# A change to a kernel

A Trainium2 kernel in Tile. Each change is traced through the code before it is run; then its result is given, and at the end why.

## The inputs

From the reference program:

~~~python
D_MODEL = 2048
BATCH = 1
SEQ = 256
DEPTH = 1
N_ATT_HEADS = 8
HEAD_DIM = 128
ATT_WIDTH = N_ATT_HEADS * HEAD_DIM
MOBA_BLOCK = 256
MOBA_TOPK = 3
Q_CHUNK = 128
N_SGU_GROUPS = 8
SGU_GROUP_DIM = 128
SGU_WIDTH = N_SGU_GROUPS * SGU_GROUP_DIM
SGU_CHUNK = 128
IN_SPLITS = (ATT_WIDTH, ATT_WIDTH, ATT_WIDTH, ATT_WIDTH,
             SGU_WIDTH, SGU_WIDTH, SGU_WIDTH,
             D_MODEL, D_MODEL)
IN_WIDTH = 4 * ATT_WIDTH + 3 * SGU_WIDTH + 2 * D_MODEL
EPS = 1e-6
NEG_INF = -1e30
kernel_name = "hybrid_moba_gmlp_gated_layer"
_drawn_inputs = setup_inputs
def setup_inputs(seed: int = 0) -> dict:
    key = jax.random.key(seed)
    ks = jax.random.split(key, 12)
    f32 = jnp.float32
    x = jax.random.normal(ks[0], (BATCH, SEQ, D_MODEL), f32)
    norm_g = 1.0 + 0.02 * jax.random.normal(ks[1], (DEPTH, D_MODEL), f32)
    w_in = jax.random.normal(ks[2], (DEPTH, D_MODEL, IN_WIDTH), f32) * D_MODEL ** -0.5
    q_norm_g = 1.0 + 0.02 * jax.random.normal(ks[3], (DEPTH, HEAD_DIM), f32)
    k_norm_g = 1.0 + 0.02 * jax.random.normal(ks[4], (DEPTH, HEAD_DIM), f32)
    sgu_norm_g = 1.0 + 0.02 * jax.random.normal(ks[5], (DEPTH, SGU_GROUP_DIM), f32)
    w_spatial = jax.random.normal(ks[6], (DEPTH, N_SGU_GROUPS, SGU_CHUNK, SGU_CHUNK), f32) * SGU_CHUNK ** -0.5
    b_spatial = 1.0 + 0.1 * jax.random.normal(ks[7], (DEPTH, N_SGU_GROUPS, SGU_CHUNK), f32)
    w_proj_a = jax.random.normal(ks[8], (DEPTH, ATT_WIDTH, D_MODEL), f32) * ATT_WIDTH ** -0.5
    w_proj_b = jax.random.normal(ks[9], (DEPTH, SGU_WIDTH, D_MODEL), f32) * SGU_WIDTH ** -0.5
    w_out = jax.random.normal(ks[10], (DEPTH, D_MODEL, D_MODEL), f32) * D_MODEL ** -0.5
    return {"x": x, "norm_g": norm_g, "w_in": w_in, "q_norm_g": q_norm_g,
            "k_norm_g": k_norm_g, "sgu_norm_g": sgu_norm_g, "w_spatial": w_spatial,
            "b_spatial": b_spatial, "w_proj_a": w_proj_a, "w_proj_b": w_proj_b,
            "w_out": w_out}
def setup_inputs(seed=0):
    import zlib
    import numpy as np
    out = dict(_drawn_inputs(seed))
    spreads = {}
    factors = {'norm_g': 6.342, 'q_norm_g': 8.0, 'k_norm_g': 8.0, 'sgu_norm_g': 8.0, 'b_spatial': 2.845}
    for name, (base, spread) in spreads.items():
        noise = np.random.default_rng([zlib.crc32(name.encode()), seed]).standard_normal(out[name].shape)
        drawn = base * np.exp(spread * noise) if base else spread * noise
        out[name] = __import__('jax').numpy.asarray(drawn.astype(out[name].dtype))
    for name, factor in factors.items():
        out[name] = (out[name] * factor).astype(out[name].dtype)
    return out
~~~

## The kernel

This version passes the check below.

~~~python
from contextlib import ExitStack
import numpy as np
import concourse.bacc as bacc
import concourse.bass as bass
import concourse.tile as tile
from concourse import mybir
from concourse.bass_utils import run_bass_kernel_spmd
from concourse.masks import make_identity
from concourse._compat import with_exitstack
F32 = mybir.dt.float32
F32R = mybir.dt.float32r
BF16 = mybir.dt.bfloat16
U8 = mybir.dt.uint8
AF = mybir.ActivationFunctionType
ALU = mybir.AluOpType
AX = mybir.AxisListType
P = 128
S = 256
D = 2048
KT = D // P
H = 8
EPS = 1e-6
NEG_INF = -1e30
ATT_SCALE = P ** -0.5
WORDS = 2048
B = 512
COLS = {"q": 0, "k": 1024, "v": 2048, "za": 3072, "ub": 4096, "vb": 5120, "zb": 6144,
        "ga": 7168, "gb": 9216}
SK = (0, 1, 2, 3)
MIXED = (4, 5, 0, 1, 6, 2, 3, 7)
LATE = (5, 6, 0, 1, 2, 3, 4, 7)
GATE = (5, 0, 1, 6, 2, 3, 4, 7)
OUT = ((0, 1, 4, 2, 5, 3, 6, 7), (4, 0, 1, 5, 2, 3, 6, 7))
PLAIN = (0, 1, 2, 3, 4, 5, 6, 7)
GATE6 = (6, 0, 1, 2, 3, 4, 5, 7)
ORDER = {"vb": (4, 5, 6, 0, 1, 2, 3, 7)}
FIVE = ("g",)
SIX = ()
SCRATCH = ("vb", "ub", "zb", "g", "out")
NVEC = KT + 2 + H
def sevens(name, c):
    return SK + (4, 5)[:2 if name == "g" and c in SIX else name in FIVE]
def schedule():
    s = []
    def quad(name, c, order):
        s.extend(("quad", name, c, kp, n) for n, kp in enumerate(order))
    quad("q", 0, PLAIN)
    for name in ("k", "v", "za", "vb", "ub", "zb"):
        quad(name, 0, ORDER.get(name, MIXED))
    for c in range(4):
        quad("g", c, GATE6 if c in SIX else GATE)
        s.extend(("proj", "proj", c, q, q) for q in range(4))
    for c in range(2):
        quad("out", c, OUT[c])
    return s
@with_exitstack
def hybrid_layer_kernel(
    ctx: ExitStack,
    tc: tile.TileContext,
    w: bass.AP,
    xT: bass.AP,
    x: bass.AP,
    wsT: bass.AP,
    sg: bass.AP,
    out: bass.AP,
):
    nc = tc.nc
    G = schedule()
    NG = len(G)
    const = ctx.enter_context(tc.tile_pool(name="const", bufs=1))
    big = ctx.enter_context(tc.tile_pool(name="big", bufs=10))
    unit = ctx.enter_context(tc.tile_pool(name="unit", bufs=10))
    wpool = ctx.enter_context(tc.tile_pool(name="wpool", bufs=6))
    small = ctx.enter_context(tc.tile_pool(name="small", bufs=4))
    psum = ctx.enter_context(tc.tile_pool(name="psum", bufs=1, space=bass.MemoryType.PSUM))
    dram = ctx.enter_context(tc.tile_pool(name="dram", bufs=1, space=bass.MemoryType.DRAM))
    def slot(dtype, name):
        return big.tile([P, WORDS], dtype, tag="big", name=name)
    def u(name, dtype=F32):
        return unit.tile([P, B], dtype, tag="u", name=name)
    def bank(b, name):
        return psum.tile([P, B], F32, tag=f"b{b}", name=name)
    def f(ap):
        return ap.bitcast(F32)
    engines = (mybir.EngineType.SP, mybir.EngineType.Pool, mybir.EngineType.Activation, mybir.EngineType.DVE,
               mybir.EngineType.PE)
    ctx.enter_context(tc.manual_schedule(engines=set(engines)))
    raw, wh, wl, th, tl = {}, {}, {}, {}, {}
    pre = {}
    ring = [dram.tile([P, B], F32, tag=f"ring{n}", name=f"ring{n}") for n in range(10)]
    def strassen(i):
        if i >= NG or G[i][0] != "quad" or G[i][1] == G[0][1]:
            return False
        return G[i][3] in sevens(*G[i][1:3])
    def load_piece(i, a, b):
        nc.sync.dma_start(raw[i][:, a:b], w[i, :, a:b])
    def new_raw(i):
        raw[i] = wpool.tile([P, WORDS], F32, tag="raw", bufs=4, name=f"raw{i}")
    def pre_copy(i):
        if i < NG and strassen(i) and G[i][1] in SCRATCH:
            pre[i] = ring[len(pre) % len(ring)]
            nc.sync.dma_start(pre[i], w[i, :, 0:B])
    def pre_sum(i):
        if i in pre:
            nc.gpsimd.dma_start(pre[i], w[i, :, B:2 * B], accum_op=ALU.add)
    def load(i, pieces=1):
        if i >= NG:
            return
        new_raw(i)
        if i in pre:
            nc.sync.dma_start(raw[i][:, 0:B], pre[i])
            load_piece(i, B, WORDS)
            return
        n = WORDS // pieces
        for a in range(pieces):
            load_piece(i, a * n, (a + 1) * n)
    def halve(h, l, r):
        nc.scalar.copy(h, r)
        nc.vector.tensor_tensor(l, r, f(h), op=ALU.subtract)
    def split(i, pieces=1, js=None, mid=(), late=()):
        def run(hook):
            for fn, a in hook:
                fn(*a)
        if i >= NG:
            run(mid)
            run(late)
            return
        r = raw[i]
        if not strassen(i):
            if i not in wh:
                wh[i] = wpool.tile([P, WORDS], F32R, tag="wh", bufs=3, name=f"wh{i}")
                wl[i] = wpool.tile([P, WORDS], F32R, tag="wl", bufs=3, name=f"wl{i}")
            n = WORDS // pieces
            for j in js or range(pieces):
                sl = slice(j * n, (j + 1) * n)
                halve(wh[i][:, sl], wl[i][:, sl], r[:, sl])
            run(mid)
            run(late)
            return
        t = wpool.tile([P, 3 * B], F32, tag="t", bufs=1, name=f"t{i}")
        wh[i] = wpool.tile([P, WORDS], F32R, tag="wh", bufs=3, name=f"wh{i}")
        wl[i] = wpool.tile([P, WORDS], F32R, tag="wl", bufs=3, name=f"wl{i}")
        th[i] = wpool.tile([P, 3 * B], F32R, tag="th", bufs=3, name=f"th{i}")
        tl[i] = wpool.tile([P, 3 * B], F32R, tag="tl", bufs=2, name=f"tl{i}")
        T1, T2, T3 = (t[:, a * B:(a + 1) * B] for a in range(3))
        if i in pre:
            nc.scalar.copy(wh[i], r)
            run(mid)
        else:
            nc.scalar.copy(wh[i][:, B:], r[:, B:])
            run(mid)
            nc.vector.tensor_tensor(r[:, 0:B], r[:, 0:B], r[:, B:2 * B], op=ALU.add)
            nc.scalar.copy(wh[i][:, 0:B], r[:, 0:B])
        nc.vector.tensor_tensor(T2, r[:, 0:B], r[:, 2 * B:3 * B], op=ALU.add)
        nc.vector.tensor_tensor(T1, T2, r[:, B:2 * B], op=ALU.subtract)
        nc.vector.tensor_tensor(T3, T2, r[:, 3 * B:], op=ALU.add)
        nc.scalar.copy(th[i], t)
        run(late)
        nc.vector.tensor_tensor(wl[i], r, f(wh[i]), op=ALU.subtract)
        nc.vector.tensor_tensor(tl[i], t, f(th[i]), op=ALU.subtract)
    X = {}
    def heads(ap):
        return ap.rearrange("p (h d) -> p h d", d=P)
    xv = u("xv")
    vec0 = xv[:, 0:NVEC]
    vec = const.tile([P, NVEC], F32, name="vec")
    xt = [slot(F32, f"xt{i}").rearrange("p (k t) -> p k t", t=S) for i in range(2)]
    xh, xl = [], []
    def load_x(p0, p1):
        nc.sync.dma_start(xt[p0 // 8][:, p0 % 8:(p1 - 1) % 8 + 1, :],
                          xT[:, NVEC + p0 * S:NVEC + p1 * S].rearrange("p (k t) -> p k t", t=S))
    new_raw(0)
    nc.sync.dma_start(xv[:, 0:NVEC + S], xT[:, 0:NVEC + S])
    load_piece(0, 0, B)
    load_piece(0, B, 2 * B)
    load_x(1, 2)
    load_piece(0, 2 * B, WORDS)
    load_x(2, 4)
    load(1, pieces=2)
    load_x(4, 8)
    load(2, pieces=2)
    load_x(8, 10)
    load(3, pieces=2)
    load_x(10, 12)
    load_x(12, 16)
    xn = [slot(F32, f"xnat{m}") for m in range(2)]
    def load_nat():
        for m in range(2):
            nc.sync.dma_start(xn[m], x[m * P:(m + 1) * P, :])
    for i in range(2):
        xh.append(slot(F32R, f"xuh{i}").rearrange("p (k t) -> p k t", t=S))
        xl.append(slot(F32R, f"xul{i}").rearrange("p (k t) -> p k t", t=S))
    warm = unit.tile([P, B], BF16, tag="u", name="warm")
    nc.vector.memset(warm, 0.0)
    ps_w = bank(0, "ps_w")
    for _ in range(8):
        nc.tensor.matmul(ps_w, warm[:, 0:P], warm, start=True, stop=True)
    def split_x(kp, js=None):
        i, a = kp // 4, 2 * (kp % 4)
        for j in js or range(2):
            src = xv[:, NVEC:NVEC + S] if kp + j == 0 else xt[i][:, a + j, :]
            nc.scalar.activation(xt[i][:, a + j, :], src, AF.Copy, scale=vec0[:, 2 * kp + j:2 * kp + j + 1])
        sl = slice(a + js[0], a + js[0] + 1) if js else slice(a, a + 2)
        src = xt[i][:, sl, :]
        nc.scalar.copy(xh[i][:, sl, :], src)
        nc.vector.tensor_tensor(xl[i][:, sl, :], src, f(xh[i][:, sl, :]), op=ALU.subtract)
    ident = const.tile([P, P], F32, name="ident")
    make_identity(nc, ident)
    mhalf = const.tile([P, 8], F32, name="mhalf")
    nc.gpsimd.memset(mhalf[:, 0:4], -0.5)
    ninf = mhalf[:, 4:5]
    nc.gpsimd.memset(ninf, NEG_INF)
    tri_f = u("tri_f").rearrange("p (h t) -> p h t", t=P)
    nc.gpsimd.memset(tri_f, 1.0)
    nc.gpsimd.affine_select(out=tri_f, in_=tri_f, pattern=[[0, 4], [1, P]], base=0,
                            channel_multiplier=-1, compare_op=ALU.is_gt, fill=0.0)
    tri = const.tile([P, 4, P], U8, name="tri")
    nc.gpsimd.tensor_copy(tri, tri_f)
    gain = const.tile([P, P], F32, name="gain")
    def load_mix():
        X["ws"] = [u(f"ws{c}") for c in range(2)]
        for c in range(2):
            t = heads(X["ws"][c])
            nc.sync.dma_start(t, wsT[:, 4 * c:4 * c + 4, :])
        nc.sync.dma_start(gain, bass.AP(tensor=sg.tensor, offset=sg.offset, ap=[[0, P], [1, P]]))
    def causal_mix():
        for c in range(2):
            t = heads(X["ws"][c])
            nc.gpsimd.affine_select(out=t, in_=t, pattern=[[0, 4], [1, P]], base=0,
                                    channel_multiplier=-1, compare_op=ALU.is_ge, fill=0.0)
    rstd = const.tile([P, 2], F32, name="rstd")
    ssum = const.tile([P, 2], F32, name="ssum")
    def rsqrt(dst, src, n, count):
        ms = small.tile([P, 8], F32, tag="ms", name="ms")
        nc.vector.tensor_scalar(ms[:, :n], src, 1.0 / count, EPS, op0=ALU.mult, op1=ALU.add)
        nc.gpsimd.tensor_tensor(dst, ms[:, :n], mhalf[:, :n], op=ALU.pow)
    def stats():
        for m in range(2):
            nc.scalar.activation(xn[m], xn[m], AF.Square, accum_out=ssum[:, m:m + 1])
        rsqrt(rstd, ssum, 2, D)
    def spare(t):
        return t.rearrange("p (k h) t -> p k h t", h=2)[:, :, 0, P:]
    def forms_4():
        Fs = u("F4").rearrange("p (a k t) -> p a k t", a=4, t=P)
        four_forms(Fs, xt[1][:, 0:2, :])
        X["F4"] = Fs[:, :, 0]
    F5h, F5l = (const.tile([P, B], F32R, name=n).rearrange("p (a k t) -> p a k t", a=4, t=P) for n in ("F5h", "F5l"))
    def forms_5():
        Fs = u("F5").rearrange("p (a k t) -> p a k t", a=4, t=P)
        four_forms(Fs, xt[1][:, 2:4, :])
        nc.scalar.copy(F5h, Fs)
        nc.vector.tensor_tensor(F5l, Fs, f(F5h), op=ALU.subtract)
    def halves_4():
        nc.scalar.copy(spare(xh[0]), X["F4"])
        nc.vector.tensor_tensor(spare(xl[0]), X["F4"], f(spare(xh[0])), op=ALU.subtract)
    def forms(src, name):
        Fs = slot(F32, f"F{name}").rearrange("p (a k t) -> p a k t", a=4, t=P)
        four_forms(Fs, src)
        X["F", name] = Fs
    def four_forms(Fs, src):
        X4 = src.rearrange("p (k h) t -> p k h t", h=2)
        a11, a12, a21, a22 = X4[:, :, 0, 0:P], X4[:, :, 1, 0:P], X4[:, :, 0, P:], X4[:, :, 1, P:]
        F = [Fs[:, a] for a in range(4)]
        nc.vector.tensor_tensor(F[0], a22, a21, op=ALU.subtract)
        nc.vector.scalar_tensor_tensor(F[1], F[0], -1.0, a11, op0=ALU.mult, op1=ALU.subtract)
        nc.vector.tensor_tensor(F[2], a11, a21, op=ALU.subtract)
        nc.vector.tensor_tensor(F[3], a12, F[1], op=ALU.add)
    def halves_f(name):
        Fh = X["Fh", name] = slot(F32R, f"Fh{name}").rearrange("p (a k t) -> p a k t", a=4, t=P)
        Fl = X["Fl", name] = slot(F32R, f"Fl{name}").rearrange("p (a k t) -> p a k t", a=4, t=P)
        nc.scalar.copy(Fh, X["F", name])
        nc.vector.tensor_tensor(Fl, X["F", name], f(Fh), op=ALU.subtract)
    def three(acc, hi, lo, bh, bl, start, stop, first=False):
        order = ((lo, bh), (hi, bh), (hi, bl))
        if first:
            order = ((hi, bh), (lo, bh), (hi, bl))
        for n, (a, b) in enumerate(order):
            nc.tensor.matmul(acc, a, b, start=(start and n == 0), stop=(stop and n == 2))
    BLK = {"12": 0, "11": 1, "22": 2, "21": 3}
    def direct(L, hs, ls, i, kp, start, stop):
        t, a = kp // 4, 2 * (kp % 4)
        order = [(c, kh) for c in range(4) for kh in range(2)]
        if i == 0:
            order = [(c, kh) for kh in range(2) for col in (1, 0) for c in (col, 2 + col)]
        for c, kh in order:
            r, col = c // 2, c % 2
            hi = hs[t][:, a + kh, r * P:(r + 1) * P]
            lo = ls[t][:, a + kh, r * P:(r + 1) * P]
            o = BLK[f"{kh + 1}{col + 1}"] * B
            three(L[c], hi, lo, wh[i][:, o:o + B], wl[i][:, o:o + B], start[c == 3] and kh == 0, stop and kh == 1,
                  first=(i == 0))
    def seven(E, L, i, kp, first, last, started, hs, ls, Fh, Fl):
        a = 2 * (kp % 4)
        def A(kh, r):
            return hs[kp // 4][:, a + kh, r * P:(r + 1) * P], ls[kp // 4][:, a + kh, r * P:(r + 1) * P]
        def Fm(n):
            if G[i][1] != "out" and kp == 4:
                return spare(hs[0])[:, n], spare(ls[0])[:, n]
            if G[i][1] != "out" and kp == 5:
                return F5h[:, n, 0], F5l[:, n, 0]
            return Fh[:, n, kp % 4, :], Fl[:, n, kp % 4, :]
        def W(b):
            o = BLK[b] * B
            return wh[i][:, o:o + B], wl[i][:, o:o + B]
        def T(n):
            if n == 0:
                return W("12")
            return th[i][:, (n - 1) * B:n * B], tl[i][:, (n - 1) * B:n * B]
        for acc, (hi, lo), (bh, bl) in ((L[0], A(1, 0), W("21")), (L[1], Fm(3), W("22")), (E[0], A(0, 0), W("11")),
                                       (E[3], Fm(0), T(0)), (E[2], Fm(2), T(1)), (E[1], Fm(1), T(2)),
                                       (L[2], A(1, 1), T(3))):
            three(acc, hi, lo, bh, bl, first if any(acc is e for e in E) else not started, last and any(acc is e for e in E))
    def early(E, name, res=None):
        c11, h, c22, c12 = (u(f"{name}_{n}") for n in ("c11", "h", "c22", "c12"))
        nc.scalar.copy(c11, E[0])
        nc.vector.tensor_tensor(h, E[1], c11, op=ALU.add)
        nc.vector.tensor_tensor(c12, E[3], h, op=ALU.add)
        nc.vector.tensor_tensor(h, E[2], h, op=ALU.add)
        nc.vector.tensor_tensor(c22, E[3], h, op=ALU.add)
        if res:
            for t, r, op in ((c11, res[0], ALU.add), (c12, res[1], ALU.subtract), (h, res[2], ALU.add),
                             (c22, res[3], ALU.subtract)):
                nc.vector.tensor_tensor(t, t, r, op=op)
        return c11, c12, h, c22
    def final_one(L, e, j, sl=slice(0, B)):
        nc.vector.tensor_tensor(e[j][:, sl], L[j][:, sl], e[j][:, sl], op=ALU.subtract if j % 2 else ALU.add)
    def final(L, e):
        for j in range(4):
            final_one(L, e, j)
        c11, c12, h, c22 = e
        return [[c11, c12], [h, c22]]
    QUARTERS = ((0, 0), (1, 0), (0, 1), (1, 1))
    def squares(name, n):
        m, c = QUARTERS[n]
        C = X[name][m][c]
        ss = X["ss", name, n] = small.tile([P, 4], F32, tag="ss", bufs=8, name="ss")
        junk = u("junk")
        scale = rstd[:, m:m + 1] if name == "k" else 1.0
        for h in range(4):
            nc.scalar.activation(junk[:, h * P:(h + 1) * P], C[:, h * P:(h + 1) * P], AF.Square,
                                 scale=scale, accum_out=ss[:, h:h + 1])
    def root(name, n):
        X["rs", name, n] = small.tile([P, 4], F32, tag="rs", bufs=8, name="rs")
        rsqrt(X["rs", name, n], X["ss", name, n], 4, P)
    def norm(name, n):
        m, c = QUARTERS[n]
        C = X[name][m][c]
        rs = X["rs", name, n]
        if name == "k":
            nc.scalar.activation(rs, rs, AF.Copy, scale=rstd[:, m:m + 1])
        for h in range(4):
            sl = C[:, h * P:(h + 1) * P]
            nc.scalar.activation(sl, sl, AF.Copy, scale=rs[:, h:h + 1])
        if name == "vb":
            t = heads(C)
            nc.vector.tensor_tensor(t, t, gain[:, None, :].to_broadcast([P, 4, P]), op=ALU.mult)
    def func(name, fn):
        for m in range(2):
            for c in range(2):
                nc.scalar.activation(X[name][m][c], X[name][m][c], fn, scale=rstd[:, m:m + 1])
    def transpose4(b, src, name):
        ps = bank(b, name)
        for h in range(4):
            nc.tensor.transpose(ps[:, h * P:(h + 1) * P], src[:, h * P:(h + 1) * P], ident)
        return ps.rearrange("p (h t) -> p h t", t=P)
    def turn_qk(name, banks):
        dst = X[name + "T"] = slot(F32, name + "T").rearrange("p (h t) -> p h t", t=S)
        col = KT + (0 if name == "q" else 1)
        for n, (m, c) in enumerate(((0, 0), (1, 0), (0, 1), (1, 1))):
            ps = transpose4(banks[n], X[name][m][c], f"ps_{name}T{m}{c}")
            nc.scalar.activation(dst[:, 4 * c:4 * c + 4, m * P:(m + 1) * P], ps, AF.Copy, scale=vec[:, col:col + 1])
    def score(banks):
        X["S1"] = slot(F32, "S1").rearrange("p (h t) -> p h t", t=S)
        for hg in range(2):
            X["S0", hg] = u(f"S0{hg}").rearrange("p (h t) -> p h t", t=P)
        qT, kT = X["qT"], X["kT"]
        n = 0
        for hg in range(2):
            for c, b in ((0, 0), (1, 0), (1, 1)):
                ps = bank(banks[n % 4], f"ps_s{c}{hg}{b}")
                n += 1
                for h in range(4):
                    nc.tensor.matmul(ps[:, h * P:(h + 1) * P], qT[:, 4 * hg + h, c * P:(c + 1) * P],
                                     kT[:, 4 * hg + h, b * P:(b + 1) * P], start=True, stop=True)
                pv = ps.rearrange("p (h t) -> p h t", t=P)
                dst = X["S0", hg] if c == 0 else X["S1"][:, 4 * hg:4 * hg + 4, b * P:(b + 1) * P]
                nc.scalar.copy(dst, pv)
                if b == c:
                    nc.vector.copy_predicated(dst, tri, ninf[:, None, :].to_broadcast([P, 4, P]))
    def scores(hg, c):
        return X["S0", hg] if c == 0 else X["S1"][:, 4 * hg:4 * hg + 4, :]
    def soft_max(hg):
        for c in range(2):
            mx = small.tile([P, 4], F32, tag="mx", name="mx")
            nc.vector.reduce_max(mx, scores(hg, c), axis=AX.X)
            nm = X["nm", c, hg] = small.tile([P, 4], F32, tag="nm", name="nm")
            nc.vector.tensor_scalar_mul(nm, mx, -ATT_SCALE)
    def soft_exp(hg):
        for c in range(2):
            s = scores(hg, c)
            sm = X["sm", c, hg] = small.tile([P, 4], F32, tag="sm", name="sm")
            for h in range(4):
                nc.scalar.activation(s[:, h, :], s[:, h, :], AF.Exp, bias=X["nm", c, hg][:, h:h + 1],
                                     scale=ATT_SCALE, accum_out=sm[:, h:h + 1])
    def soft_sum(hg):
        for c in range(2):
            rc = X["rc", c, hg] = small.tile([P, 4], F32, tag="rc", bufs=4, name="rc")
            nc.vector.reciprocal(rc, X["sm", c, hg])
    def turn_p(hg, banks):
        pt = X["PT", hg] = slot(F32, f"PT{hg}")[:, 0:12 * P].rearrange("p (n h t) -> p n h t", n=3, t=P)
        for n, (c, b) in enumerate(((0, 0), (1, 0), (1, 1))):
            s = scores(hg, c)
            ps = bank(banks[n], f"ps_p{hg}{n}")
            for h in range(4):
                nc.tensor.transpose(ps[:, h * P:(h + 1) * P], s[:, h, b * P:(b + 1) * P], ident)
            nc.scalar.activation(pt[:, n], ps.rearrange("p (h t) -> p h t", t=P), AF.Copy, scale=rstd[:, b:b + 1])
    def attend(hg, banks):
        v, pt = X["v"], X["PT", hg]
        for c in range(2):
            ps = bank(banks[c], f"ps_a{hg}{c}")
            for h in range(4):
                sl = slice(h * P, (h + 1) * P)
                nc.tensor.matmul(ps[:, sl], pt[:, c, h, :], v[0][hg][:, sl], start=True, stop=(c == 0))
                if c == 1:
                    nc.tensor.matmul(ps[:, sl], pt[:, 2, h, :], v[1][hg][:, sl], start=False, stop=True)
            za = X["za"][c][hg]
            for h in range(4):
                sl = slice(h * P, (h + 1) * P)
                nc.scalar.activation(za[:, sl], za[:, sl], AF.Copy, scale=X["rc", c, hg][:, h:h + 1])
            with tc.high_priority():
                nc.vector.tensor_tensor(za, ps, za, op=ALU.mult)
    def mix(banks):
        for c in range(2):
            for m in range(2):
                vn = X["vb"][m][c]
                ps = bank(banks[2 * c + m], f"ps_m{c}{m}")
                for j in range(4):
                    sl = slice(j * P, (j + 1) * P)
                    nc.tensor.matmul(ps[:, sl], X["ws"][c][:, sl], vn[:, sl], start=True, stop=True)
                for j in range(4):
                    sl = slice(j * P, (j + 1) * P)
                    g = KT + 2 + 4 * c + j
                    nc.scalar.activation(vn[:, sl], ps[:, sl], AF.Identity, bias=vec[:, g:g + 1])
    def spatial():
        for m in range(2):
            for c in range(2):
                nc.vector.tensor_tensor(X["ub"][m][c], X["ub"][m][c], X["vb"][m][c], op=ALU.mult)
    def gate_b():
        for m in range(2):
            for c in range(2):
                nc.vector.tensor_tensor(X["zb"][m][c], X["zb"][m][c], X["ub"][m][c], op=ALU.mult)
    def halves(dst_h, dst_l, ps):
        nc.scalar.copy(dst_h, ps)
        nc.vector.tensor_tensor(dst_l, ps, f(dst_h), op=ALU.subtract)
    def turn_z(name, banks):
        X[name + "h"] = slot(F32R, name + "h").rearrange("p (k t) -> p k t", t=S)
        X[name + "l"] = slot(F32R, name + "l").rearrange("p (k t) -> p k t", t=S)
        for n, (m, c) in enumerate(((0, 0), (1, 0), (0, 1), (1, 1))):
            ps = transpose4(banks[n % len(banks)], X[name][m][c], f"ps_{name}{m}{c}")
            d = (slice(None), slice(4 * c, 4 * c + 4), slice(m * P, (m + 1) * P))
            halves(X[name + "h"][d], X[name + "l"][d], ps)
    def turn_m(c, banks):
        i = c % 2
        for a in ("mh", "ml") + (("mf",) if i == 0 else ()):
            if (a, i) not in X:
                X[a, i] = slot(F32 if a == "mf" else F32R, f"{a}{i}").rearrange("p (k t) -> p k t", t=S)
        for m in range(2):
            ps = transpose4(banks[m % len(banks)], X["m", c][m], f"ps_mT{c}{m}")
            d = (slice(None), slice(c // 2, 8, 2), slice(m * P, (m + 1) * P))
            if i == 0:
                nc.scalar.copy(X["mf", i][d], ps)
            if c == 0 and m == 1:
                continue
            halves(X["mh", i][d], X["ml", i][d], ps)
    def merge(c, Y):
        g = X["g", c]
        for m in range(2):
            nc.vector.tensor_tensor(g[m][0], Y[m], g[m][0], op=ALU.mult)
        for m in range(2):
            nc.vector.tensor_tensor(g[m][1], Y[2 + m], g[m][1], op=ALU.mult)
            nc.vector.tensor_tensor(g[m][0], g[m][0], g[m][1], op=ALU.add)
        X["m", c] = [g[0][0], g[1][0]]
    def mm_rows(acc, hl, i, kts, k0, first, last, by_row=False):
        order = [(kk, m) for kk in range(4) for m in range(2)]
        if by_row:
            order = [(kk, m) for m in range(2) for kk in range(4)]
        for kk, m in order:
            hi, lo = hl(k0 + kk, m)
            three(acc[m], hi, lo, wh[i][:, kk * B:(kk + 1) * B], wl[i][:, kk * B:(kk + 1) * B],
                  first and kk == 0, last and kk == 3)
    xres = {}
    def load_res(c):
        xres[c] = [u(f"xres{c}{j}") for j in range(4)]
        for j, t in enumerate(xres[c]):
            m, o = j // 2, (2 * c + j % 2) * B
            nc.scalar.dma_start(t, x[m * P:(m + 1) * P, o:o + B])
    def post_out(c, L, e):
        for j in range(4):
            m, o = j // 2, (2 * c + j % 2) * B
            pieces = 2 if (c, j) == (1, 3) else 1
            n = B // pieces
            for a in range(pieces):
                sl = slice(a * n, (a + 1) * n)
                final_one(L, e, j, sl)
                nc.sync.dma_start(out[m * P:(m + 1) * P, o + a * n:o + (a + 1) * n], e[j][:, sl])
    first = {}
    for i, g in enumerate(G):
        first.setdefault((g[1], g[2]), i)
    later = {}
    def at(i, fn, *a, when="post"):
        later.setdefault((i, when), []).append((fn, a))
    free = {}
    def aux(fn, *a, n0=0, n1=4):
        fn(*a, free["banks"][n0:n1])
    i0 = first["q", 0]
    at(i0 + 3, load_nat)
    at(i0 + 4, lambda: nc.scalar.copy(vec, vec0))
    at(i0 + 4, forms_4)
    at(i0 + 4, forms_5)
    at(i0 + 5, lambda: forms(xt[0], "x"))
    at(i0 + 5, stats)
    at(i0 + 6, halves_f, "x")
    at(i0 + 8, halves_4)
    def normalise(name, i):
        for n in range(4):
            at(i + n, squares, name, n)
            at(i + 1 + n, root, name, n)
            at(i + 2 + n, norm, name, n)
    i0 = first["k", 0]
    normalise("q", i0 + 1)
    i0 = first["v", 0]
    at(i0 + 0, turn_qk, "q", None)
    normalise("k", i0 + 1)
    i0 = first["za", 0]
    at(i0 + 0, turn_qk, "k", None)
    at(i0 + 1, score, None)
    for hg in range(2):
        at(i0 + 2 + hg, soft_max, hg)
        at(i0 + 3 + hg, soft_exp, hg, when="mid")
        at(i0 + 4 + hg, soft_sum, hg)
    i0 = first["vb", 0]
    at(i0 + 0, turn_p, 0, None)
    at(i0 + 0, func, "za", AF.Silu, when="mid")
    at(i0 + 1, turn_p, 1, None)
    at(i0 + 1, attend, 0, None)
    at(i0 + 2, attend, 1, None)
    at(i0 + 3, load_mix)
    i0 = first["ub", 0]
    at(i0 + 0, turn_z, "za", None)
    at(i0 + 0, causal_mix)
    at(i0 + 1, func, "vb", AF.Gelu_apprx_tanh, when="mid")
    normalise("vb", i0 + 2)
    i0 = first["zb", 0]
    at(i0 + 0, mix, None)
    at(i0 + 1, func, "ub", AF.Gelu_apprx_tanh, when="mid")
    at(i0 + 2, spatial)
    i0 = first["g", 0]
    at(i0 + 1, func, "zb", AF.Silu, when="mid")
    at(i0 + 5, gate_b)
    at(first["proj", 0] + 0, turn_z, "zb", "late")
    i0 = first["proj", 3]
    at(i0 + 0, turn_m, 0, "L01")
    at(i0 + 1, turn_m, 2, "L23")
    at(i0 + 2, lambda: forms(X["mf", 0], "m"), when="pre")
    at(i0 + 2, halves_f, "m", when="pre")
    at(i0 + 2, turn_m, 1, "L01")
    i0 = first["out", 0]
    at(i0 + 0, turn_m, 3, "L3")
    at(i0 + 2, load_res, 0)
    at(first["out", 1] - 1, load_res, 1)
    split_x(0, [0])
    split(0, 4, [0])
    split(0, 4, [1])
    split_x(0, [1])
    split(0, 4, [2])
    split(0, 4, [3])
    for kp in range(1, 4):
        split_x(kp)
        if kp < 2:
            split(kp, 4)
    def fac(name):
        if name == "out":
            return [X.get(("mh", i)) for i in range(2)], [X.get(("ml", i)) for i in range(2)]
        return xh, xl
    def direct22(i):
        return any(not strassen(j) for j in range(i - G[i][4], i))
    SOON = {first["proj", 3] + 3}
    E, L = [0, 2, 4, 3], [1, 5, 6, 7]
    e = None
    def take(i, when):
        return later.pop((i, when), [])
    def run(todo):
        for fn, a in todo:
            a = list(a)
            if a and fn in (turn_qk, score, turn_p, attend, turn_z, mix, turn_m):
                if a[-1] is None:
                    a[-1] = list(E)
                    if fn is turn_p and a[0] == 1:
                        a[-1] = [E[3], E[0], E[1]]
                    if fn is attend:
                        a[-1] = E[2 * a[0]:]
                elif a[-1] == "late":
                    a[-1] = E[2:4] + L[0:2]
                elif a[-1] == "L01":
                    a[-1] = L[0:2]
                elif a[-1] == "L23":
                    a[-1] = L[2:4]
                elif a[-1] == "L3":
                    a[-1] = L[3:4]
            fn(*a)
    for i, (kind, name, c, kp, n) in enumerate(G):
        if i:
            load(i + 3)
        pre_copy(i + 11)
        pre_sum(i + 8)
        plain = i < 8
        done = []
        if kind == "quad":
            if n == 0:
                if i and G[i - 1][0] == "quad":
                    E, L = L, E
                Lt = [bank(b, f"acc_{name}{c}_{j}") for j, b in enumerate(L[:3])]
                Et, begun = None, False
            if len(Lt) == 3 and (plain or not strassen(i)):
                Lt.append(bank(L[3], f"acc_{name}{c}_3"))
            if strassen(i) and Et is None:
                Et = [bank(b, f"seven_{name}{c}_{j}") for j, b in enumerate(E)]
            if strassen(i):
                left = [j for j in range(i + 1, i + 8 - n) if strassen(j)]
                f8 = "m" if name == "out" else "x"
                seven(Et, Lt, i, kp, not begun, not left, n > 0, *fac(name), X["Fh", f8], X["Fl", f8])
                begun = True
                if not left:
                    done.append(("early", Et, f"{name}{c}", xres.get(c) if name == "out" else None))
            else:
                direct(Lt, *fac(name), i, kp, (n == 0, not direct22(i)), n == 7)
            if n == 7:
                done.append(("quad", Lt))
        elif kind == "proj":
            if n % 2 == 0:
                Y = (Y if n else []) + [bank(E[n + m], f"y{n}_{c}{m}") for m in range(2)]
            z = ("za", "zb")[n // 2]
            def hl(k, m):
                return (X[z + "h"][:, k, m * P:(m + 1) * P], X[z + "l"][:, k, m * P:(m + 1) * P])
            mm_rows(Y[n // 2 * 2:], hl, i, None, 4 * (n % 2), n % 2 == 0, n % 2 == 1)
            if n == 3:
                done.append(("proj", Y))
        def evacuate(i=i, name=name, c=c, plain=plain, done=done):
            nonlocal e
            for what, *a in done:
                if what == "early":
                    e = early(*a)
                elif what == "proj":
                    merge(c, *a)
                elif plain:
                    X[name] = [[u(f"{name}{m}{j}") for j in range(2)] for m in range(2)]
                    for j in range(4):
                        nc.scalar.activation(X[name][j // 2][j % 2], a[0][j], AF.Copy, scale=rstd[:, j // 2:j // 2 + 1])
                elif name == "out":
                    post_out(c, a[0], e)
                elif name == "g":
                    X["g", c] = final(a[0], e)
                    for m in range(2):
                        for j in range(2):
                            nc.scalar.activation(X["g", c][m][j], X["g", c][m][j], AF.Sigmoid, scale=rstd[:, m:m + 1])
                else:
                    X[name] = final(a[0], e)
        run(take(i, "pre"))
        soon = i in SOON
        split(i + 2, 2 if i < 2 else 1, mid=take(i, "mid"), late=[(evacuate, ())] if soon else ())
        if i < 4:
            split_x(i + 4)
        if not soon:
            evacuate()
        run(take(i, "post"))
def weight_stream(w_in, w_proj_a, w_proj_b, w_out):
    g = []
    wi = w_in.reshape(KT, P, -1)
    wo = w_out.reshape(KT, P, -1)
    pa = w_proj_a.reshape(8, P, -1)
    pb = w_proj_b.reshape(8, P, -1)
    for kind, name, c, kp, n in schedule():
        if kind == "quad":
            if name == "g":
                c0 = [COLS["ga"] + c * B, COLS["gb"] + c * B]
            elif name == "out":
                c0 = [2 * c * B, (2 * c + 1) * B]
            else:
                c0 = [COLS[name], COLS[name] + B]
            src = wo if name == "out" else wi
            blk = {f"{a + 1}{b + 1}": src[kp + 8 * a, :, c0[b]:c0[b] + B] for a in range(2) for b in range(2)}
            g.append(np.concatenate([blk["12"], blk["11"], blk["22"], blk["21"]], axis=1))
        else:
            q = n % 2
            g.append((pa, pb)[n // 2][4 * q:4 * q + 4, :, c * B:(c + 1) * B].transpose(1, 0, 2).reshape(P, WORDS))
    return np.ascontiguousarray(np.stack(g))
def kernel(x, norm_g, w_in, q_norm_g, k_norm_g, sgu_norm_g, w_spatial, b_spatial,
           w_proj_a, w_proj_b, w_out):
    x = np.asarray(x)
    xs = x[0]
    pair = [kp + 8 * h for kp in range(8) for h in range(2)]
    ins = {
        "w": weight_stream(*(np.asarray(a)[0] for a in (w_in, w_proj_a, w_proj_b, w_out))),
        "xT": np.ascontiguousarray(np.concatenate(
            [np.asarray(norm_g)[0].reshape(KT, P)[pair].T, np.asarray(q_norm_g)[0][:, None],
             np.asarray(k_norm_g)[0][:, None], np.asarray(b_spatial)[0].T,
             xs.reshape(S, KT, P)[:, pair].transpose(2, 1, 0).reshape(P, KT * S)], axis=1)),
        "x": np.ascontiguousarray(xs),
        "wsT": np.ascontiguousarray(np.asarray(w_spatial)[0].transpose(2, 0, 1)),
        "sg": np.ascontiguousarray(np.asarray(sgu_norm_g)[0]),
    }
    nc = bacc.Bacc("TRN2", target_bir_lowering=False, num_devices=1, dynamic_dma_scratch_size=1024)
    args = [nc.dram_tensor(f"in_{n}", a.shape, mybir.dt.from_np(a.dtype), kind="ExternalInput").ap()
            for n, a in ins.items()]
    args.append(nc.dram_tensor("out_0", (S, D), F32, kind="ExternalOutput").ap())
    with tile.TileContext(nc) as tc:
        hybrid_layer_kernel(tc, *args)
    r = run_bass_kernel_spmd(nc, [{f"in_{n}": a for n, a in ins.items()}], core_ids=[0])
    return r.results[0]["out_0"].reshape(x.shape)
~~~

## The check

Each version is built for the chip and then run in the instruction-level simulator with its race detector on. The run must end, and the outputs must be finite and agree with the reference within bounds. A version can fail by a data race, a semaphore race, a deadlock, NaN or inf, wrong values, a read of memory that it has not written, or a refusal by the build. The simulator fills memory that was never written with NaN and refuses most reads of bytes that still belong to an earlier tile. Tile gives a tile its slot at its first write; tiles of one tag take their slots in the order in which the code first writes them, while other ready work may be reordered; a deadlock over slots is found when the kernel is built.

## Change 1, to the kernel above

~~~diff
--- before.py
+++ after.py
@@ -1,3 +1,4 @@
+import inspect
 from contextlib import ExitStack
 import numpy as np
 import concourse.bacc as bacc
@@ -30,7 +31,7 @@
 MIXED = (4, 5, 0, 1, 6, 2, 3, 7)
 LATE = (5, 6, 0, 1, 2, 3, 4, 7)
 GATE = (5, 0, 1, 6, 2, 3, 4, 7)
-OUT = ((0, 1, 4, 2, 5, 3, 6, 7), (4, 0, 1, 5, 2, 3, 6, 7))
+OUT = ((0, 1, 2, 4, 3, 5, 6, 7), (4, 0, 1, 5, 2, 3, 6, 7))
 PLAIN = (0, 1, 2, 3, 4, 5, 6, 7)
 GATE6 = (6, 0, 1, 2, 3, 4, 5, 7)
 ORDER = {"vb": (4, 5, 6, 0, 1, 2, 3, 7)}
@@ -366,8 +367,9 @@
     def turn_qk(name, banks):
         dst = X[name + "T"] = slot(F32, name + "T").rearrange("p (h t) -> p h t", t=S)
         col = KT + (0 if name == "q" else 1)
-        for n, (m, c) in enumerate(((0, 0), (1, 0), (0, 1), (1, 1))):
-            ps = transpose4(banks[n], X[name][m][c], f"ps_{name}T{m}{c}")
+        ps = [transpose4(banks[n], X[name][m][c], f"ps_{name}T{m}{c}") for n, (m, c) in enumerate(QUARTERS)]
+        yield
+        for (m, c), ps in zip(QUARTERS, ps):
             nc.scalar.activation(dst[:, 4 * c:4 * c + 4, m * P:(m + 1) * P], ps, AF.Copy, scale=vec[:, col:col + 1])
     def score(banks):
         X["S1"] = slot(F32, "S1").rearrange("p (h t) -> p h t", t=S)
@@ -408,11 +410,15 @@
             nc.vector.reciprocal(rc, X["sm", c, hg])
     def turn_p(hg, banks):
         pt = X["PT", hg] = slot(F32, f"PT{hg}")[:, 0:12 * P].rearrange("p (n h t) -> p n h t", n=3, t=P)
+        PS = []
         for n, (c, b) in enumerate(((0, 0), (1, 0), (1, 1))):
             s = scores(hg, c)
-            ps = bank(banks[n], f"ps_p{hg}{n}")
+            PS.append(bank(banks[n], f"ps_p{hg}{n}"))
             for h in range(4):
-                nc.tensor.transpose(ps[:, h * P:(h + 1) * P], s[:, h, b * P:(b + 1) * P], ident)
+                nc.tensor.transpose(PS[n][:, h * P:(h + 1) * P], s[:, h, b * P:(b + 1) * P], ident)
+        yield
+        for n, (c, b) in enumerate(((0, 0), (1, 0), (1, 1))):
+            ps = PS[n]
             nc.scalar.activation(pt[:, n], ps.rearrange("p (h t) -> p h t", t=P), AF.Copy, scale=rstd[:, b:b + 1])
     def attend(hg, banks):
         v, pt = X["v"], X["PT", hg]
@@ -430,13 +436,17 @@
             with tc.high_priority():
                 nc.vector.tensor_tensor(za, ps, za, op=ALU.mult)
     def mix(banks):
+        PS = []
+        for n, (m, c) in enumerate(QUARTERS):
+            ps = bank(banks[n], f"ps_m{c}{m}")
+            for j in range(4):
+                sl = slice(j * P, (j + 1) * P)
+                nc.tensor.matmul(ps[:, sl], X["ws"][c][:, sl], X["vb"][m][c][:, sl], start=True, stop=True)
+            PS.append(ps)
+        yield
         for c in range(2):
             for m in range(2):
-                vn = X["vb"][m][c]
-                ps = bank(banks[2 * c + m], f"ps_m{c}{m}")
-                for j in range(4):
-                    sl = slice(j * P, (j + 1) * P)
-                    nc.tensor.matmul(ps[:, sl], X["ws"][c][:, sl], vn[:, sl], start=True, stop=True)
+                vn, ps = X["vb"][m][c], PS[2 * c + m]
                 for j in range(4):
                     sl = slice(j * P, (j + 1) * P)
                     g = KT + 2 + 4 * c + j
@@ -455,17 +465,19 @@
     def turn_z(name, banks):
         X[name + "h"] = slot(F32R, name + "h").rearrange("p (k t) -> p k t", t=S)
         X[name + "l"] = slot(F32R, name + "l").rearrange("p (k t) -> p k t", t=S)
-        for n, (m, c) in enumerate(((0, 0), (1, 0), (0, 1), (1, 1))):
-            ps = transpose4(banks[n % len(banks)], X[name][m][c], f"ps_{name}{m}{c}")
+        ps = [transpose4(banks[n], X[name][m][c], f"ps_{name}{m}{c}") for n, (m, c) in enumerate(QUARTERS)]
+        yield
+        for (m, c), ps in zip(QUARTERS, ps):
             d = (slice(None), slice(4 * c, 4 * c + 4), slice(m * P, (m + 1) * P))
             halves(X[name + "h"][d], X[name + "l"][d], ps)
-    def turn_m(c, banks):
+    def turn_m(c, ms, banks):
         i = c % 2
         for a in ("mh", "ml") + (("mf",) if i == 0 else ()):
             if (a, i) not in X:
                 X[a, i] = slot(F32 if a == "mf" else F32R, f"{a}{i}").rearrange("p (k t) -> p k t", t=S)
-        for m in range(2):
-            ps = transpose4(banks[m % len(banks)], X["m", c][m], f"ps_mT{c}{m}")
+        PS = [transpose4(b, X["m", c][m], f"ps_mT{c}{m}") for m, b in zip(ms, banks)]
+        yield
+        for m, ps in zip(ms, PS):
             d = (slice(None), slice(c // 2, 8, 2), slice(m * P, (m + 1) * P))
             if i == 0:
                 nc.scalar.copy(X["mf", i][d], ps)
@@ -559,13 +571,14 @@
     at(i0 + 5, gate_b)
     at(first["proj", 0] + 0, turn_z, "zb", "late")
     i0 = first["proj", 3]
-    at(i0 + 0, turn_m, 0, "L01")
-    at(i0 + 1, turn_m, 2, "L23")
+    at(i0 + 0, turn_m, 0, (0, 1), "L01")
+    at(i0 + 1, turn_m, 2, (0, 1), "L23")
     at(i0 + 2, lambda: forms(X["mf", 0], "m"), when="pre")
     at(i0 + 2, halves_f, "m", when="pre")
-    at(i0 + 2, turn_m, 1, "L01")
+    at(i0 + 2, turn_m, 1, (0, 1), "L01")
     i0 = first["out", 0]
-    at(i0 + 0, turn_m, 3, "L3")
+    at(i0 + 0, turn_m, 3, (0,), "L3")
+    at(i0 + 1, turn_m, 3, (1,), "L3")
     at(i0 + 2, load_res, 0)
     at(first["out", 1] - 1, load_res, 1)
     split_x(0, [0])
@@ -589,7 +602,7 @@
     e = None
     def take(i, when):
         return later.pop((i, when), [])
-    def run(todo):
+    def run(todo, i):
         for fn, a in todo:
             a = list(a)
             if a and fn in (turn_qk, score, turn_p, attend, turn_z, mix, turn_m):
@@ -607,7 +620,10 @@
                     a[-1] = L[2:4]
                 elif a[-1] == "L3":
                     a[-1] = L[3:4]
-            fn(*a)
+            rest = fn(*a)
+            if inspect.isgenerator(rest):
+                next(rest)
+                at(i + 1, next, rest, None, when="mid")
     for i, (kind, name, c, kp, n) in enumerate(G):
         if i:
             load(i + 3)
@@ -660,19 +676,17 @@
                     post_out(c, a[0], e)
                 elif name == "g":
                     X["g", c] = final(a[0], e)
-                    for m in range(2):
-                        for j in range(2):
-                            nc.scalar.activation(X["g", c][m][j], X["g", c][m][j], AF.Sigmoid, scale=rstd[:, m:m + 1])
+                    at(i + 1, func, ("g", c), AF.Sigmoid, when="mid")
                 else:
                     X[name] = final(a[0], e)
-        run(take(i, "pre"))
+        run(take(i, "pre"), i)
         soon = i in SOON
         split(i + 2, 2 if i < 2 else 1, mid=take(i, "mid"), late=[(evacuate, ())] if soon else ())
         if i < 4:
             split_x(i + 4)
         if not soon:
             evacuate()
-        run(take(i, "post"))
+        run(take(i, "post"), i)
 def weight_stream(w_in, w_proj_a, w_proj_b, w_out):
     g = []
     wi = w_in.reshape(KT, P, -1)
~~~

### Trace

1. The diff in order.
 - `inspect` is imported; nothing on the chip changes.
 - `OUT[0]` becomes (0,1,2,4,3,5,6,7): the order of kp in the first out quad.
 - `turn_qk`, `turn_p`, `mix`, `turn_z` and `turn_m` become generators: TensorE work into PSUM tags b0..b7 comes first, then `yield`, then the ACT/DVE evacuation.
 - `turn_m` gains `ms`; the c=3 call is split into two on bank L[3].
 - `run` takes `i`, advances a generator once, and files the remainder with `at(i + 1, next, rest, None, when="mid")`.
 - The Sigmoid on `X["g", c]` moves to the next step's mid.

2. Order inside one step i. The printed sequence is: matmuls, `run(take(i, "pre"), i)`, then `split(i + 2, ..., mid=take(i, "mid"), ...)`, then `evacuate()`, then post. So a post at step i has its evacuation at i+1, after pre(i+1) and before post(i+1). `next(rest, None)` absorbs StopIteration. Every branch of `split`, including `i >= NG`, runs mid, so no remainder is dropped.

3. OUT. Strassen kps for out are 0..3, now at n=0,1,2,4. kp=4 at n=3 is direct: `Lt` gains L[3] there, and `direct22` finds only strassen steps before it, so `start[c == 3]` is True. `left` is empty at n=4, so `early` runs at out+4 and `load_res` 0 ran at out+2. Does kp=4 read `mh1` too soon? It needs c=1 and c=3. The c=3 rows m=0 land at out+1 mid and m=1 at out+2 mid, both before out+3. L[3] is reused at out+1 post, after the m=0 evacuation, and again at out+3. This closes.

4. turn_qk. q: transposes at v+0, evacuation at v+1 mid; `seven` first writes E at v+2 (MIXED has kp 4,5 first). k: evacuation at za+1 mid, and `score` is at za+1 post, so kT exists in time. Closed by the mid-before-post order.

5. turn_p and attend. turn_p(0) evacuates at vb+1 mid, attend(0) is vb+1 post: `PT0` is ready. turn_p(1) puts its PSUM in E[3], E[0], E[1] at vb+1 post, and attend(0) then asks for E[0], E[1] while those evacuations are filed for vb+2 mid. Is that a cycle? PE stalls at attend(0). DVE stalls on `za, ps, za`. ACT has only the `za` scalings, which need `rc`, then `nc.scalar.copy(wh[i], r)` for vb+4. That needs the wh slot of vb+1, whose matmuls precede attend(0) on PE and whose `wl` subtraction came at vb-1. The raw tile arrives by DMA. ACT therefore reaches the evacuations, which need only the finished transposes and a big slot; qT and kT are dead after `score`. The stall ends, so there is no cycle. attend(1) at vb+2 post has `PT1` and free banks. The first strassen kp of vb is at n=3, later still.

6. mix. `PS` is filled in QUARTERS order (m,c) = (0,0),(1,0),(0,1),(1,1), and read as `PS[2 * c + m]`: indexes 0,1,2,3 name those same pairs. All matmuls read `vn` before the ACT writes over it. Evacuation is zb+1 mid, `spatial` is zb+2 post. E is first reused at zb+2. Closes.

7. turn_z. za: evacuation ub+1 mid, E reused at ub+2. zb: banks E[2],E[3],L[0],L[1] at proj0+0, evacuation proj0+1 mid; Y takes E[2],E[3] at proj0+2 and reads `zbh` there. Closes. Operands stay legal: ACT and DVE read PSUM and write SBUF, as the Trainium skill's PSUM page allows.

8. Sigmoid. `final` stores `X["g", c]` at g n=7; `func` with key ("g", c) runs at proj+0 mid; `merge` is at proj n=3. Each of the four tiles is scaled by `rstd[:, m]` as before. Closes.

9. turn_m at i0 = first["proj", 3]. Does each reader of `mf0` come after its writers?
 - i0+0 post: `turn_m, 0` transposes into L[0], L[1]; evacuation at i0+1 mid. With `slice(c // 2, 8, 2)` and c=0 it writes k = 0,2,4,6 of `mf0`.
 - i0+1 post: `turn_m, 2` transposes into L[2], L[3]; its remainder is filed for i0+2 mid. With c=2 that remainder writes k = 1,3,5,7 of `mf0`.
 - i0+2 pre: `at(i0 + 2, lambda: forms(X["mf", 0], "m"), when="pre")` and `halves_f, "m"`.
 By step 2, pre at i0+2 precedes mid at i0+2. So `forms` is issued before the c=2 evacuation. Before the change the whole of `turn_m, 2` ran at i0+1 post, ahead of it.

10. What `forms` reads. `four_forms` views `src.rearrange("p (k h) t -> p k h t", h=2)`; h=1 is the odd k. a12 and a22 are `X4[:, :, 1, ...]`, the rows of c=2. The first DVE instruction, `F[0], a22, a21`, reads odd k, columns 128..255. No earlier line writes odd k of this tile: the only writer is `nc.scalar.copy(X["mf", i][d], ps)` in the late remainder. Could dependency tracking delay the read until that write? The read comes first in the code, so the write is ordered after it, not before.

11. What those bytes hold. `mf0` has tag "big" with 10 slots. By then xt, xnat, xuh/xul, Fx, Fhx/Flx, qT, kT, S1, PT and z halves have passed through, over 20 tiles, so `mf0` sits in a recycled slot. The odd k still belong to an earlier tile, and the check refuses such a read. Were the slot fresh, it would be NaN from never-written memory; either way it is a read of unwritten bytes.

12. Remaining place: `turn_m, 1` at i0+2 post uses L[0], L[1], evacuated at i0+1 mid for c=0; its own evacuation is i0+3 mid, before out+0. Closes.

13. Weighing. The PE stall of step 5 resolves, and the other moved evacuations land before their readers. The `forms` read of odd k in `mf0` precedes its only writer on every schedule. The forecast is a refusal of a read of unwritten bytes or an earlier tile's.

Verdict before the run: it reads memory that it has not written, or goes out of bounds (chance of passing: 4 in 100).

### Result

The version read memory that it had not written, or went out of bounds.

~~~text
RuntimeError: Attempt to read data for sbuf tensor mf0_4409 (id: 597) accessed memory that's potentially conflicting with
  - Flx_442 (line 79, id: 59)
~~~

## Trying a fix

Steps 9 and 10 found this fault: `mf0_4409` (id: 597) is the tile `forms` reads too early. Its unwritten bytes still belong to `Flx_442` (id: 59, line 79), the recycled "big" slot of step 11. The repair must put both hooks after the c=2 remainder.

~~~diff
--- before.py
+++ after.py
@@ -574,6 +574,6 @@
     at(i0 + 0, turn_m, 0, (0, 1), "L01")
     at(i0 + 1, turn_m, 2, (0, 1), "L23")
-    at(i0 + 2, lambda: forms(X["mf", 0], "m"), when="pre")
-    at(i0 + 2, halves_f, "m", when="pre")
+    at(i0 + 2, lambda: forms(X["mf", 0], "m"))
+    at(i0 + 2, halves_f, "m")
     at(i0 + 2, turn_m, 1, (0, 1), "L01")
     i0 = first["out", 0]
~~~

Post at i0+2 follows the mid that writes odd k of `mf0`, so `forms` reads written bytes. A mid hook would not do: registered earlier, it would run before the remainder. `Fhm` and `Flm` exist two steps before out+0 reads them. The "big" order stays Fm, Fhm, Flm, mh1, ml1, and za's halves are last read at i0+1, leaving slots. The remaining risk is an unseen second fault in the out quads; it looks small. Chance of passing: 91 in 100.

The patched version passed the check.

The run confirms that `forms` and `halves_f` as post hooks of `i0 + 2` close the fault, and that nothing later fails the check. The patched version was not run on a chip. The patch cures the fault and keeps every deferred evacuation. It gives up the place of both hooks ahead of that step's `split` and `evacuate`. By the code, `pre` at `i0 + 3` would also follow the write; no run tested it.

## Why change 1 failed

Tile orders a read after a write only where the write stands first in the code. The passing kernel had the same `pre` entries, protected because all of `turn_m, 2` ran at `i0 + 1` post. By the code a chip would be harmed: the later write is ordered after the read, so the forms would be built from stale words (not run).

The trace in hindsight. Steps 9 and 10 decided it, and both hold. Step 11 holds one false count: "over 20 tiles". The tiles of tag `big` first written before `mf0` are exactly 20: two xt, two xnat, four xuh/xul, three Fx/Fhx/Flx, qT, kT, S1, two PT and four z halves. Ten slots are recycled either way. The failing run stopped at this read; the patched version ran to the end. So step 5's doubt about a slot deadlock is settled, and the out quads, with step 3's second `turn_m, 3` evacuation, passed the check as well.

To carry over. When an evacuation is split off and deferred to a later hook, list every reader of the values it writes to its destination and see that each stands after the evacuation in the code, by step and, within one step, by hook order: here a `pre` reader ran before the deferred `mid` writer of the same step.
